# A change to a kernel

A Trainium2 kernel in raw Bass. Each change is traced through the code before it is run; then its result is given, and at the end why.

## The inputs

From the reference program:

~~~python
D_MODEL = 1024
BATCH = 1
SEQ = 1024
DEPTH = 1
HEAD_DIM = 64
N_HEADS_DIL = 8
N_HEADS_SB = 8
DIL_WIDTH = N_HEADS_DIL * HEAD_DIM
SB_WIDTH = N_HEADS_SB * HEAD_DIM
DIL_PATTERNS = ((128, 1), (512, 4), (2048, 16))
BLOCK = 128
ROPE_THETA = 500000.0
ROPE_DIM = HEAD_DIM // 4
N_MEM = 256
N_HEADS_MEM = 4
MEM_HEAD_DIM = 128
MEM_WIDTH = N_HEADS_MEM * MEM_HEAD_DIM
D_FF = -(-(8 * D_MODEL) // (3 * 256)) * 256
IN_COLS = 3 * DIL_WIDTH + 3 * SB_WIDTH + 2 * D_MODEL
RMS_EPS = 1e-6
MAX_POS_OFFSET = 1024
kernel_name = "hybrid_dilated_stickbreak_gated_block"
_drawn_inputs = setup_inputs
def setup_inputs(seed: int = 0) -> dict:
    key = jax.random.key(seed)
    ks = jax.random.split(key, 20)
    def w(k, shape):
        return jax.random.normal(k, shape, jnp.float32) * (shape[-2] ** -0.5)
    def gain(k, shape):
        return 1.0 + 0.01 * jax.random.normal(k, shape, jnp.float32)
    x = jax.random.normal(ks[0], (BATCH, SEQ, D_MODEL), jnp.float32)
    mem = jax.random.normal(ks[1], (BATCH, N_MEM, D_MODEL), jnp.float32)
    offs = jax.random.randint(ks[2], (BATCH, 1), 0, MAX_POS_OFFSET, dtype=jnp.int32)
    positions = offs + jnp.arange(SEQ, dtype=jnp.int32)[None, :]
    return {
        "x": x,
        "mem": mem,
        "positions": positions,
        "g_mix": gain(ks[3], (DEPTH, D_MODEL)),
        "w_in": w(ks[4], (DEPTH, D_MODEL, IN_COLS)),
        "w_up_a": w(ks[5], (DEPTH, DIL_WIDTH, D_MODEL)),
        "w_up_b": w(ks[6], (DEPTH, SB_WIDTH, D_MODEL)),
        "w_out": w(ks[7], (DEPTH, D_MODEL, D_MODEL)),
        "g_mem_q": gain(ks[8], (DEPTH, D_MODEL)),
        "g_mem_kv": gain(ks[9], (DEPTH, D_MODEL)),
        "w_q_mem": w(ks[10], (DEPTH, D_MODEL, MEM_WIDTH)),
        "w_kv_mem": w(ks[11], (DEPTH, D_MODEL, 2 * MEM_WIDTH)),
        "w_o_mem": w(ks[12], (DEPTH, MEM_WIDTH, D_MODEL)),
        "g_ffn": gain(ks[13], (DEPTH, D_MODEL)),
        "w_ffn_gate": w(ks[14], (DEPTH, D_MODEL, D_FF)),
        "w_ffn_up": w(ks[15], (DEPTH, D_MODEL, D_FF)),
        "w_ffn_down": w(ks[16], (DEPTH, D_FF, D_MODEL)),
        "g_final": gain(ks[17], (D_MODEL,)),
    }
def setup_inputs(seed=0):
    import zlib
    import numpy as np
    out = dict(_drawn_inputs(seed))
    spreads = {}
    factors = {'g_mix': 8.0, 'g_mem_q': 8.0, 'g_mem_kv': 8.0, 'g_ffn': 7.79, 'g_final': 5.751}
    for name, (base, spread) in spreads.items():
        noise = np.random.default_rng([zlib.crc32(name.encode()), seed]).standard_normal(out[name].shape)
        drawn = base * np.exp(spread * noise) if base else spread * noise
        out[name] = __import__('jax').numpy.asarray(drawn.astype(out[name].dtype))
    for name, factor in factors.items():
        out[name] = (out[name] * factor).astype(out[name].dtype)
    return out
~~~

## The kernel

This version passes the check below. Parts that the changes do not touch are left out, as marked.

~~~python
from contextlib import ExitStack
import concourse.bass as bass
from concourse import mybir
ALU = mybir.AluOpType
ACT = mybir.ActivationFunctionType
F32 = mybir.dt.float32
F32R = mybir.dt.float32r
I32 = mybir.dt.int32
AX_X = mybir.AxisListType.X
P = 128
T = 1024
D = 1024
KT = D // P
HALF = 512
NB = T // P
HD = 64
PAIRS = 4
NM = 256
MH = 4
FF = 2816
FPAIRS = FF // P // 2
EPS = 1e-6
TINY = -1.0e30
NEG_MAX = -3.0e38
TILES_IN = 10
N_TILES = PAIRS * TILES_IN + KT + KT + MH + 2 * MH + KT // 2 + 6 * FPAIRS
G_MIX, G_MEMQ, G_MEMKV, G_FFN, G_FINAL = (KT * n for n in range(5))
UNITS = 32
ORDER = [(h, (b if h == 0 else NB - 1 - b)) for b in range(NB) for h in range(2)]
LAG = 3
SLOTS = UNITS + 4
class Plan:
    def __init__(self, names, passes, transposes):
        self.names = names
        self.units = {n: 2 * k for k, n in enumerate(names)}
        self.tile = {n: k for k, n in enumerate(m for m in names if m[0] != "T")}
        self.fill = [[] for _ in range(SLOTS)]
        self.end = {}
        todo = [(n, half, p) for n in names for half in range(2) for p in (range(3) if n[0] != "T" else (None,))]
        t_slots = list(transposes)
        for s in range(SLOTS):
            left = passes[s]
            while todo and (left or todo[0][2] is None):
                n, half, p = todo[0]
                if p is None:
                    if t_slots[0] > s:
                        break
                    t_slots.pop(0)
                else:
                    left -= 1
                self.fill[s].append(todo.pop(0))
                if p in (2, None):
                    self.end[(n, half)] = s
        assert not todo and not t_slots
        self.after = {"dve": [[] for _ in range(SLOTS + 3)], "act": [[] for _ in range(SLOTS + 3)]}
        def then(engine, slot, *what):
            self.after[engine][slot].append(what)
        for (n, half), s in self.end.items():
            if n[0] == "T":
                then("act", s + 1, "v_hi", n, half)
                then("dve", s + 1, "v_lo", n, half)
            else:
                then("dve", s + 1, "read", n, half)
        for n in names:
            s = self.end[(n, 1)]
            if n in ("KB", "QB"):
                then("act", s + 2, "hi", n)
                then("dve", s + 3, "lo", n)
            elif n in ("QA", "KA"):
                then("act", s + 2, "swap", n)
                then("dve", s + 3, "rope", n)
                then("act", s + 4, "hi", n)
                then("dve", s + 5, "lo", n)
            elif n[0] == "G":
                then("act", min(s + 2, SLOTS), "store", n)
ROUND = Plan(("KB", "QB", "VB", "G0", "TB", "G1", "QA", "KA", "VA", "G2", "TA", "G3"),
             [2] * 10 + [1] * 4 + [0] + [1] * 4 + [2] * 13 + [0] + [2] * 3, (13, 15, 31, 33))
LAST = Plan(("KB", "QB", "VB", "TB", "G0", "G1", "G2", "G3"),
            [1] * 12 + [2] * 3 + [0] * 3 + [2] * 6 + [1] * 12, (16, 16))
RAW = {"QA": 0, "KA": 1, "VA": 2, "KB": 0, "QB": 1, "VB": 2, "G0": 0, "G1": 1, "G2": 0, "G3": 1}
SPLIT_NUMBER = {"KB": 3, "QB": 4, "QA": 5, "KA": 6, "TB": 3, "TA": 5}
HEAD_UNITS = 8
HEAD_TILES = 3
def blk(n, size=P):
    return slice(n * size, (n + 1) * size)
def build(nc, xT, memT, positions, gains, weights, ident_d, rope_d, bias_d, mask_d, outT):
    with ExitStack() as ctx:
        gates_d = nc.dram_tensor("gates_scratch", [2 * KT, P, T], F32, kind="Internal").ap()
        o_d = nc.dram_tensor("o_scratch", [KT, P, T], F32, kind="Internal").ap()
        def sem(name):
            return ctx.enter_context(nc.semaphore(name))
        def keep(name, shape, dt):
            return ctx.enter_context(nc.sbuf_tensor(name, shape, dt))
        stage = keep("w_stage", [P, 2, KT * P], F32)
        w_hi = keep("w_hi", [P, 2, KT * P], F32R)
        w_lo = keep("w_lo", [P, 2, KT * P], F32R)
        n_hi = keep("n_hi", [P, KT, T], F32R)
        n_lo = keep("n_lo", [P, KT, T], F32R)
        rms = keep("rms", [P, T], F32)
        ident = keep("ident", [P, P], F32)
        mean_w = keep("mean_w", [P, P], F32)
        gain = keep("gain", [P, 5 * KT], F32)
        eps_col = keep("eps_col", [P, 1], F32)
        rope_c = keep("rope_c", [P, 2], F32)
        stat = keep("stat", [P, 4, 4], F32)
        def phase(*tensors):
            with ExitStack() as p:
                return [p.enter_context(nc.sbuf_tensor(n, s, d)) for n, s, d in tensors]
# ... lines 109 to 113 left out
        (sin_t, cos_t, qkA_q_hi, qkA_q_lo, qkA_k_hi, qkA_k_lo, qkB_q_hi, qkB_q_lo, qkB_k_hi,
         qkB_k_lo, vA, vB, pt_hi, pt_lo, rows, e_row, r_row, raw, swap, bias_A, mask_B,
         o_low, o_sum) = phase(
            ("sin_m", [P, T], F32), ("cos_m", [P, T], F32),
            *[(f"qk{n}", [P, T], F32R) for n in range(8)],
            ("vA", [P, NB, 2, 2, HD], F32R), ("vB", [P, NB, 2, 2, HD], F32R),
            ("pt_hi", [P, T], F32R), ("pt_lo", [P, T], F32R),
            ("rows", [P, 4, T], F32), ("e_row", [P, 2, T], F32), ("r_row", [P, T], F32),
            ("raw", [P, 3, T], F32), ("swap", [P, T], F32),
            ("bias_A", [P, T], F32), ("mask_B", [P, P], F32),
            ("o_low", [HD, 2, P], F32), ("o_sum", [HD, 2, P], F32))
        qk = {"A": (qkA_q_hi, qkA_q_lo, qkA_k_hi, qkA_k_lo), "B": (qkB_q_hi, qkB_q_lo, qkB_k_hi, qkB_k_lo)}
        v_of = {"A": vA, "B": vB}
# ... lines 127 to 143 left out
        ps = ctx.enter_context(nc.psum_tensor("ps", [P, 8, HALF], F32))
# ... lines 145 to 156 left out
        swap_in, rope_done = [sem("swap_q"), sem("swap_k")], sem("rope_done")
        qk_hi_s, qk_lo_s, vt_hi_s = sem("qk_hi"), sem("qk_lo"), sem("vt_hi")
        gate_out = [sem("gate_out0"), sem("gate_out1")]
        logits_full, logits_free = sem("logits_full"), sem("logits_free")
        max_ready, exp_ready, pA_ready, pB_ready = sem("max_ready"), sem("exp_ready"), sem("pA_ready"), sem("pB_ready")
        abs_ready, soft_ready, arg_ready = sem("abs_ready"), sem("soft_ready"), sem("arg_ready")
        pt_full, pt_hi_s, pt_lo_s, av_full = sem("pt_full"), sem("pt_hi_s"), sem("pt_lo_s"), sem("av_full")
        o_low_s, o_sum_s, o_out = sem("o_low_s"), sem("o_sum_s"), [sem("o_out0"), sem("o_out1")]
        o_in, o_hi_s, o_lo_s = [sem("o_in0"), sem("o_in1")], sem("o_hi_s"), sem("o_lo_s")
        g_in, g_ready = [sem("g_in0"), sem("g_in1")], sem("g_ready")
# ... lines 167 to 178 left out
        B_MIX = 2
        B_ROUND = B_MIX + HEAD_UNITS
        BANKS_ROUND = 2 * len(ROUND.names)
        B_GATED = B_ROUND + (PAIRS - 1) * BANKS_ROUND + 2 * len(LAST.names)
        B_OUT = B_GATED + 4 * KT
        B_QM = B_OUT + 2 * KT
        B_KV = B_QM + 2 * MH
        B_OM = B_KV + 2 * MH
        B_FF = B_OM + 2 * KT
        B_FF_LOOP = B_FF + 8
        B_END = B_FF_LOOP + 24 * (FPAIRS - 1)
        W_GATED = PAIRS * TILES_IN
        W_OUT = W_GATED + KT
        W_QM = W_OUT + KT
        W_KV = W_QM + MH
        W_OM = W_KV + 2 * MH
        W_FF = W_OM + KT // 2
        W_FF_LOOP = W_FF + 4
        W_END = W_FF_LOOP + 6 * (FPAIRS - 1)
        assert W_END + 2 == N_TILES
        def apart(eng):
            eng.nop(nofuse=True)
# ... lines 201 to 217 left out
        def _(pool):
            def split(b, loaded, tile_free, number):
                pool.wait_ge(w_in_s[b], loaded)
                if tile_free is not None:
                    pool.wait_ge(w_begun, tile_free)
                apart(pool)
                pool.tensor_scalar(w_hi[:, b, :], stage[:, b, :], 1.0, 1.0, ALU.mult, ALU.mult).then_inc(w_rounded, 1)
                pool.wait_ge(w_rounded, number)
                pool.tensor_tensor(w_lo[:, b, :], stage[:, b, :], w_hi[:, b, :].bitcast(F32),
                                   ALU.subtract).then_inc(w_split, 1)
# ... lines 228 to 233 left out
        def _(pe):
            def passes(bank, units, mv_hi, mv_lo, which, ks, first, last):
                n = 0
                total = len(which) * len(ks)
                for p in which:
                    w = w_lo if p == 2 else w_hi
                    mv = mv_lo if p == 1 else mv_hi
                    for k in ks:
                        b, c = units(k)
                        ins = pe.matmul(bank, w[:, b, c:c + P], mv(k), start=(first and n == 0),
                                        stop=(last and n == total - 1))
                        if n == 0:
                            lead = ins
                        n += 1
                return lead, ins
            def begin_tile(number):
                pe.wait_ge(w_split, number)
            def product(bank, b, half, which=(0, 1, 2), hi=None, lo=None):
                hi, lo = hi or n_hi, lo or n_lo
                return passes(bank, lambda k: (b, k * P), lambda k: hi[:, k, blk(half, HALF)],
                              lambda k: lo[:, k, blk(half, HALF)], which, range(KT), which[0] == 0, which[-1] == 2)
            def mean(number):
                pe.wait_ge(summed, number)
                for half in range(2):
                    pe.matmul(ps[:, 6 + half, :], mean_w[:], rms[:, blk(half, HALF)], start=True,
                              stop=True).then_inc(mean_full, 1)
# ... lines 260 to 265 left out
            def unit_pass(tile_number, buffer, half, p, banks_read):
                if p == 0:
                    if half == 0:
                        begin_tile(tile_number)
                    pe.wait_ge(bank_free, banks_read)
                lead, last = product(ps[:, half, :], buffer, half, (p,))
                if p == 0 and half == 0:
                    lead.then_inc(w_begun, 1)
                if p == 2:
                    last.then_inc(bank_full, 1)
            def v_transposes(first_bank, unit, half, v_read):
                pe.wait_ge(bank_free, first_bank + (unit - 1))
                pe.wait_ge(bank_free, v_read)
                for n in range(4):
                    ins = pe.transpose(ps[:, half, blk(n)], raw[:, 2, blk(half * 4 + n)], ident[:])
                ins.then_inc(bank_full, 1)
            def round_(i, plan):
                base = i * UNITS
                bank = i * BANKS_ROUND + B_ROUND
                def logits(u):
                    m = "AB"[u // 16]
                    hd, qb = ORDER[u % 16]
                    q_hi, q_lo, k_hi, k_lo = qk[m]
                    if u == 0:
                        pe.wait_ge(qk_lo_s, i * 4 + 2)
                    if u == 16:
                        pe.wait_ge(qk_lo_s, i * 4 + 4)
                    if u:
                        pe.wait_ge(logits_free, base + u)
                    hs = slice(hd * HD, (hd + 1) * HD)
                    width = (qb + 1) * P
                    for c in range(0, width, HALF):
                        w = min(HALF, width - c)
                        for n, (a, b) in enumerate(((q_hi, k_hi), (q_hi, k_lo), (q_lo, k_hi))):
                            ins = pe.matmul(ps[:, 2 + c // HALF, 0:w], a[hs, blk(qb)], b[hs, c:c + w],
                                            start=(n == 0), stop=(n == 2))
                    ins.then_inc(logits_full, 1)
                def transposes(u):
                    if u < 16:
                        pe.wait_ge(pA_ready, i * 16 + (u + 1))
                    else:
                        pe.wait_ge(pB_ready, i * 16 + (u - 15))
                    if u:
                        pe.wait_ge(pt_lo_s, base + u)
                    for kb in range(ORDER[u % 16][1] + 1):
                        ins = pe.transpose(ps_t[:, blk(kb)], rows[:, u % 4, blk(kb)], ident[:])
                    ins.then_inc(pt_full, 1)
                def attend(u):
                    hd, qb = ORDER[u % 16]
                    v = v_of["AB"[u // 16]]
                    if u == 0:
                        pe.wait_ge(bank_free, bank)
                    if u == 16:
                        pe.wait_ge(bank_free, bank + (plan.units["TB"] + 2))
                    pe.wait_ge(pt_lo_s, base + (u + 1))
                    if u >= 2:
                        pe.wait_ge(o_sum_s, base + (u - 1))
                    n = 0
                    for kb in range(qb + 1):
                        for part in (pt_hi, pt_lo):
                            ins = pe.matmul(ps[:, 6 + u % 2, 0:P], v[:, kb, hd, :, :].rearrange("p a d -> p (a d)"),
                                            part[:, blk(kb)], start=(n == 0), stop=(n == 2 * qb + 1))
                            n += 1
                    ins.then_inc(av_full, 1)
                for s in range(SLOTS):
                    if s < UNITS:
                        logits(s)
                    if 0 <= s - LAG < UNITS:
                        transposes(s - LAG)
                    for name, half, p in plan.fill[s]:
                        unit = plan.units[name] + half
                        if p is None:
                            v_transposes(bank, unit, half, bank + (plan.units["V" + name[1]] + 2))
                        else:
                            tile = HEAD_TILES + plan.tile[name]
                            unit_pass(i * TILES_IN + (tile + 1), tile % 2, half, p, bank + (unit - 1))
                    if 0 <= s - LAG < UNITS:
                        attend(s - LAG)
            for tile in range(3):
                for half in range(2):
                    for p in range(3):
                        unit_pass(tile + 1, tile % 2, half, p, B_MIX + max(0, 2 * tile + half - 1))
            for half in range(2):
                v_transposes(B_MIX, 6 + half, half, B_MIX + 6)
            with pe.Fori(0, PAIRS - 1) as i:
                round_(i, ROUND)
            round_(PAIRS - 1, LAST)
            pe.wait_ge(o_lo_s, KT)
            pe.wait_ge(bank_free, B_GATED)
            with pe.Fori(0, KT // 2) as i:
                for b in range(2):
                    begin_tile(i * 2 + (W_GATED + b + 1))
                    for c in range(4):
                        half, m = c // 2, c % 2
                        n = 4 * b + c
                        pe.wait_ge(bank_free, i * 8 + (B_GATED + n - 3))
                        lead, last = passes(
                            ps[:, n % 4, :], lambda k: (b, k * P), lambda k: n_hi[:, k, blk(half, HALF)],
                            lambda k: n_lo[:, k, blk(half, HALF)], (0, 1, 2), range(4 * m, 4 * m + 4), True, True)
                        if c == 0:
                            lead.then_inc(w_begun, 1)
                        last.then_inc(bank_full, 1)
            pe.wait_ge(m_lo_s, 2 * KT)
            with pe.Fori(0, KT // 2) as i:
                for b in range(2):
                    begin_tile(i * 2 + (W_OUT + b + 1))
                    for half in range(2):
                        n = 2 * b + half
# ... lines 374 to 396 left out
            for t in range(2 * MH):
# ... lines 398 to 403 left out
                else:
                    for mt in range(2):
                        n = 0
                        for a, w in ((mg_hi, w_hi), (mg_lo, w_hi), (mg_hi, w_lo)):
                            for k in range(KT):
                                last = pe.matmul(bank[:, blk(mt)], a[:, k, blk(mt)], w[:, t % 2, blk(k)],
                                                 start=(n == 0), stop=(n == 3 * KT - 1))
                                if mt == 0 and n == 0:
                                    lead = last
                                n += 1
# ... lines 414 to 418 left out
            MU = MH * NB
# ... lines 420 to 463 left out
            def wide(b, start, ring_at):
                for half in range(2):
                    pe.wait_ge(bank_free, start + (half - 3))
                    lead, last = product(ps[:, ring_at + half, :], b, half)
                    if half == 0:
                        lead.then_inc(w_begun, 1)
                    last.then_inc(bank_full, 1)
            def down(tile, buffer, start, ring_at):
                for n in range(KT):
# ... lines 473 to 475 left out
                    for half in range(2):
                        c = 2 * n + half
                        pe.wait_ge(bank_free, start + (c - 3))
                        lead, last = passes(
# ... lines 480 to 482 left out
                            (0, 1, 2), range(2), True, True)
                        if n % 4 == 0 and half == 0:
                            lead.then_inc(w_begun, 1)
                        last.then_inc(bank_full, 1)
# ... lines 487 to 505 left out
        def _(act):
            steps = [0]
            def step(ins, base=0):
                steps[0] += 1
                ins.then_inc(act_step, 1)
                act.wait_ge(act_step, base + steps[0])
# ... lines 512 to 514 left out
            def factors(number):
                if number == 1:
                    act.wait_ge(bank_free, B_MIX)
                else:
                    act.wait_ge(rms_raw, number - 1)
                step(act.activation(rms[:], rms[:], ACT.Ln))
                act.activation(rms[:], rms[:], ACT.Exp, scale=-0.5).then_inc(rms_ready, 1)
# ... lines 522 to 531 left out
            act.activation(sin_t[:], rnd[:, 0, :], ACT.Sin).then_inc(sin_ready, 1)
            act.wait_ge(ang_ready, 2)
            act.activation(cos_t[:], rnd[:, 1, :], ACT.Sin).then_inc(sin_ready, 1)
            act.wait_ge(sin_ready, 2)
            act.dma_start(bias_A[:], bias_d).then_inc(bias_in, 16)
            act.dma_start(mask_B[:], mask_d).then_inc(bias_in, 16)
            act.preload_act_table_set("natural_log_exp_and_others")
            def swap_dma(n, src):
                for head in (0, HD):
                    for to, of in ((0, 8), (8, 0)):
                        act.dma_start(swap[head + to:head + to + 8, :], raw[head + of:head + of + 8, src, :]
                                      ).then_inc(swap_in[n], 16)
            def round_hi(name):
                m, which = name[1], name[0]
                act.activation(qk[m][0 if which == "Q" else 2][:], raw[:, RAW[name], :], ACT.Copy).then_inc(qk_hi_s, 1)
            def v_hi(m, half, bank_filled):
                act.wait_ge(bank_full, bank_filled)
                act.activation(v_of[m][:, blk(half, 4), :, 0, :],
                               ps[:, half, :].rearrange("p (n h d) -> p n h d", n=4, h=2), ACT.Copy
                               ).then_inc(vt_hi_s, 1)
            for n, name in enumerate(("QA", "KA")):
                act.wait_ge(bank_free, B_MIX + 2 * n + 2)
                swap_dma(n, n)
                act.wait_ge(rope_done, n + 1)
                round_hi(name)
            for half in range(2):
                v_hi("A", half, B_MIX + 6 + half + 1)
            def round_(i, plan):
                base = i * UNITS
                bank = i * BANKS_ROUND + B_ROUND
                for s in range(SLOTS + 1):
                    u = s
                    if 16 <= u < UNITS:
                        width = (ORDER[u % 16][1] + 1) * P
                        act.wait_ge(logits_full, base + (u + 1))
                        act.activation(rows[:, u % 4, 0:width], ps_rows[:, 0:width], ACT.Copy, scale=HD ** -0.5
                                       ).then_inc(logits_free, 1)
                    u = s - LAG - 1
                    if 0 <= u < UNITS:
                        act.wait_ge(av_full, base + (u + 1))
                        if u >= 2:
                            act.wait_ge(o_sum_s, base + (u - 1))
                        act.activation(o_low[:, u % 2, :], ps[HD:P, 6 + u % 2, 0:P], ACT.Copy).then_inc(o_low_s, 1)
                    u = s - LAG
                    if 0 <= u < UNITS:
                        width = (ORDER[u % 16][1] + 1) * P
                        act.wait_ge(pt_full, base + (u + 1))
                        act.activation(pt_hi[:, 0:width], ps_t[:, 0:width], ACT.Copy).then_inc(pt_hi_s, 1)
                    u = s - 2
                    if 16 <= u < UNITS:
                        row = rows[:, u % 4, 0:(ORDER[u % 16][1] + 1) * P]
                        act.wait_ge(arg_ready, i * 16 + (u - 15))
                        act.activation(row, row, ACT.Exp).then_inc(pB_ready, 1)
                    u = s
                    if u < UNITS:
                        width = (ORDER[u % 16][1] + 1) * P
                        if u < 16:
                            row = rows[:, u % 4, 0:width]
                            c = u % 4
                            act.wait_ge(max_ready, i * 16 + (u + 1))
                            act.activation(row, row, ACT.Exp, scale=HD ** -0.5, bias=stat[:, 1, c:c + 1],
                                           accum_out=stat[:, 2, c:c + 1]).then_inc(exp_ready, 1)
                        else:
                            e = e_row[:, u % 2, 0:width]
                            act.wait_ge(abs_ready, i * 16 + (u - 15))
                            act.activation(e, e, ACT.Exp).then_inc(act_step, 1)
                            act.wait_ge(act_step, i * 16 + (STEPS_ACT + u - 15))
                            act.activation(e, e, ACT.Ln, bias=1.0).then_inc(soft_ready, 1)
                    for what, name, *rest in plan.after["act"][s]:
                        unit = plan.units[name]
                        if what == "v_hi":
                            v_hi(name[1], rest[0], bank + (unit + rest[0] + 1))
                        elif what == "swap":
                            act.wait_ge(bank_free, bank + (unit + 2))
                            swap_dma(RAW[name], RAW[name])
                        elif what == "hi":
                            if name[1] == "A":
                                act.wait_ge(rope_done, i * 2 + (3 + RAW[name]))
                            else:
                                act.wait_ge(bank_free, bank + (unit + 2))
                            round_hi(name)
                        elif what == "store":
                            m = int(name[1])
                            act.wait_ge(bank_free, bank + (unit + 2))
                            act.dma_start(gates_d[bass.ds(i * 4 + m, 1), :, :].rearrange("o p n -> p (o n)"),
                                          raw[:, RAW[name], :]).then_inc(gate_out[m % 2], 16)
                    u = s - LAG - 2
                    if 0 <= u < UNITS:
                        store_o(i, u)
            def store_o(i, u):
                hd, qb = ORDER[u % 16]
                act.wait_ge(o_sum_s, i * UNITS + (u + 1))
                dst = o_d[bass.ds(i + 4 * (u // 16), 1), hd * HD:(hd + 1) * HD, blk(qb)].rearrange("o p n -> p (o n)")
                act.dma_start(dst, o_sum[:, u % 2, :]).then_inc(o_out[u % 2], 16)
            STEPS_ACT = steps[0]
            with act.Fori(0, PAIRS - 1) as i:
                round_(i, ROUND)
            round_(PAIRS - 1, LAST)
            steps[0] += PAIRS * 16
            for b in range(2):
                act.wait_ge(o_out[b], PAIRS * UNITS // 2 * 16)
                act.wait_ge(gate_out[b], PAIRS * 2 * 16)
            act.wait_ge(o_sum_s, PAIRS * UNITS)
            act.wait_ge(bank_full, B_GATED)
            act.wait_ge(bank_free, B_GATED)
            def load_o(k):
                act.dma_start(o_stage[:, k % 2, :], o_d[k]).then_inc(o_in[k % 2], 16)
            def load_gates(j, b):
                for g, at in ((g_a, 0), (g_b, KT)):
                    act.dma_start(g[:, b, :], gates_d[bass.ds(j + at, 1), :, :].rearrange("o p n -> p (o n)")
                                  ).then_inc(g_in[b], 16)
            load_o(0)
            load_o(1)
            load_gates(0, 0)
            load_gates(1, 1)
            for k in range(KT):
                act.wait_ge(o_in[k % 2], 16 * (k // 2 + 1))
                act.activation(n_hi[:, k, :], o_stage[:, k % 2, :], ACT.Copy).then_inc(o_hi_s, 1)
                if 1 <= k < KT - 1:
                    act.wait_ge(o_lo_s, k)
                    load_o(k + 1)
            act.preload_act_table(ACT.Sigmoid)
            def gated(i, more):
                for b in range(2):
                    act.wait_ge(g_in[b], i * 32 + 32)
                    for g in (g_a, g_b):
                        act.activation(g[:, b, :], g[:, b, :], ACT.Sigmoid).then_inc(g_ready, 1)
                    for half in range(2):
                        act.wait_ge(y_ready, i * 4 + (2 * b + half + 1))
                        apart(act)
                        act.activation(m_hi[:, bass.ds(i * 2 + b, 1), blk(half, HALF)].rearrange("p o n -> p (o n)"),
                                       y_a[:, half, :], ACT.Copy).then_inc(m_hi_s, 1)
                    if more:
                        load_gates(i * 2 + (b + 2), b)
# ... lines 666 to 674 left out
            def next_operand(j, number, g, banks):
                act.wait_ge(bank_free, banks)
                hj = h[:, j, :] if isinstance(j, int) else h[:, bass.ds(j, 1), :].rearrange("p o n -> p (o n)")
                nj = n_hi[:, j, :] if isinstance(j, int) else n_hi[:, bass.ds(j, 1), :].rearrange("p o n -> p (o n)")
                gj = gain[:, g + j:g + j + 1] if isinstance(j, int) else gain[:, bass.ds(j + g, 1)]
                apart(act)
                act.activation(nj, hj, ACT.Copy, scale=gj).then_inc(nhi_ready, 1)
                act.wait_ge(summed, number + KT)
                apart(act)
                act.activation(sq[:], hj, ACT.Square).then_inc(squared, 1)
# ... lines 685 to 688 left out
            def q_round(t):
                act.wait_ge(bank_free, B_QM + 2 * t + 2)
                act.activation(qm_hi[:, t, :], q_t[:], ACT.Copy).then_inc(qm_hi_s, 1)
# ... lines 692 to 712 left out
            MU = MH * NB
# ... lines 714 to 735 left out
            def hidden(f, gate_out_of_psum, number):
                act.wait_ge(bank_free, gate_out_of_psum)
                act.activation(g_f[:, f, :], g_f[:, f, :], ACT.Silu).then_inc(silu_ready, 1)
                act.wait_ge(hidden_ready, number)
                act.activation(a_hi[:, f, :], u_f[:, f, :], ACT.Copy).then_inc(a_hi_s, 1)
# ... lines 741 to 755 left out
        def _(dve):
            steps = [0]
            def step(ins, base=0):
                steps[0] += 1
                ins.then_inc(dve_step, 1)
                dve.wait_ge(dve_step, base + steps[0])
            def flat(ap):
                return ap.rearrange("p o n -> p (o n)")
            def raw_factors(number):
                dve.wait_ge(mean_full, 2 * number - 2)
                dve.tensor_scalar(rms[:], flat(ps[:, 6:8, :]), EPS, None, ALU.add).then_inc(rms_raw, 1)
            dve.memset(mean_w[:], 1.0 / D)
            step(dve.memset(rms[:], 0.0))
            dve.wait_ge(const_in, 48)
            for k in range(KT):
                dve.wait_ge(nhi_ready, k + 1)
                dve.scalar_tensor_tensor(n_lo[:, k, :], x_f[:, k, :], gain[:, G_MIX + k:G_MIX + k + 1],
                                         n_hi[:, k, :].bitcast(F32), ALU.mult, ALU.subtract).then_inc(nlo_ready, 1)
                dve.wait_ge(squared, k + 1)
                if k:
                    dve.wait_ge(summed, k)
                dve.tensor_tensor(rms[:], rms[:], sq0[:, k % 2, :], ALU.add).then_inc(summed, 1)
            dve.wait_ge(bank_full, 2)
            for half in range(2):
                dve.tensor_scalar(rms[:, blk(half, HALF)], ps[:, half, :], EPS, None, ALU.add).then_inc(bank_free, 1)
            dve.wait_ge(pos_in, 16)
            step(dve.tensor_copy(ang[:], pos_i[:]))
            step(dve.tensor_scalar(ang[:], ang[:], rope_c[:, 0:1], None, ALU.mult))
            big = 12582912.0
            step(dve.tensor_scalar(rnd[:, 0, :], ang[:], 0.15915494309189535, big, ALU.mult, ALU.add))
            step(dve.tensor_scalar(rnd[:, 0, :], rnd[:, 0, :], -big, None, ALU.add))
            for part in (6.28125, 0.0019350051879882812, 3.0199159819390456e-07):
                step(dve.scalar_tensor_tensor(ang[:], rnd[:, 0, :], -part, ang[:], ALU.mult, ALU.add))
            pi = 3.1415925
            step(dve.tensor_scalar(ang[:], ang[:], pi, -pi, ALU.min, ALU.max))
            step(dve.scalar_tensor_tensor(rnd[:, 1, :], ang[:], -1.0, ang[:], ALU.mult, ALU.max))
            dve.tensor_scalar(rnd[:, 0, :], ang[:], rope_c[:, 1:2], None, ALU.mult).then_inc(ang_ready, 1)
            dve.tensor_scalar(rnd[:, 1, :], rnd[:, 1, :], -1.0, pi / 2, ALU.mult, ALU.add).then_inc(ang_ready, 1)
            dve.wait_ge(sin_ready, 2)
            step(dve.memset(swap[:], 0.0))
            dve.wait_ge(bias_in, 32)
            dve.wait_ge(rms_ready, 1)
            def read_out(name, half, bank_unit):
                dve.wait_ge(bank_full, bank_unit + 1)
                dve.tensor_tensor(raw[:, RAW[name], blk(half, HALF)], ps[:, half, :], rms[:, blk(half, HALF)],
                                  ALU.mult).then_inc(bank_free, 1)
            def lo_part(name, number, filled):
                dst, hi = qk[name[1]][1 if name[0] == "Q" else 3], qk[name[1]][0 if name[0] == "Q" else 2]
                dve.wait_ge(bank_free, filled)
                dve.wait_ge(qk_hi_s, number)
                dve.tensor_tensor(dst[:], raw[:, RAW[name], :], hi[:].bitcast(F32), ALU.subtract).then_inc(qk_lo_s, 1)
            def rope(src, swapped, follow):
                dve.wait_ge(swap_in[src], swapped)
                follow(dve.tensor_tensor(swap[:], swap[:], sin_t[:], ALU.mult))
                follow(dve.tensor_tensor(raw[:, src, :], raw[:, src, :], cos_t[:], ALU.mult))
                dve.tensor_tensor(raw[:, src, :], raw[:, src, :], swap[:], ALU.add).then_inc(rope_done, 1)
            def v_lo(m, half, number):
                v = v_of[m]
                dve.wait_ge(vt_hi_s, number)
                dve.tensor_tensor(v[:, blk(half, 4), :, 1, :],
                                  ps[:, half, :].rearrange("p (n h d) -> p n h d", n=4, h=2),
                                  v[:, blk(half, 4), :, 0, :].bitcast(F32), ALU.subtract).then_inc(bank_free, 1)
            read_out("QA", 0, B_MIX)
            read_out("QA", 1, B_MIX + 1)
            read_out("KA", 0, B_MIX + 2)
            rope(0, 64, step)
            read_out("KA", 1, B_MIX + 3)
            lo_part("QA", 1, B_MIX + 2)
            read_out("VA", 0, B_MIX + 4)
            rope(1, 64, step)
            read_out("VA", 1, B_MIX + 5)
            lo_part("KA", 2, B_MIX + 4)
            for half in range(2):
                v_lo("A", half, half + 1)
            def round_(i, plan, links):
                base = i * UNITS
                bank = i * BANKS_ROUND + B_ROUND
                local = [0]
                def link(ins):
                    local[0] += 1
                    ins.then_inc(dve_step, 1)
                    dve.wait_ge(dve_step, i * LINKS + (steps[0] + local[0]))
                for s in range(SLOTS + 2):
                    u = s
                    if u < UNITS:
                        width = (ORDER[u % 16][1] + 1) * P
                        row = rows[:, u % 4, 0:width]
                        c = u % 4
                        if u < 16:
                            dve.wait_ge(logits_full, base + (u + 1))
                            apart(dve)
                            dve.tensor_tensor_reduce(
                                out=row, in0=ps_rows[:, 0:width], in1=bias_A[:, T - width:T], scale=1.0,
                                scalar=NEG_MAX, op0=ALU.add, op1=ALU.max, accum_out=stat[:, 0, c:c + 1]
                            ).then_inc(logits_free, 1)
                            dve.wait_ge(logits_free, base + (u + 1))
                            dve.tensor_scalar(stat[:, 1, c:c + 1], stat[:, 0, c:c + 1], -HD ** -0.5, None, ALU.mult
                                              ).then_inc(max_ready, 1)
                        else:
                            dve.wait_ge(logits_free, base + (u + 1))
                            link(dve.tensor_tensor(row[:, width - P:width], row[:, width - P:width], mask_B[:], ALU.add))
                            dve.scalar_tensor_tensor(e_row[:, u % 2, 0:width], row, -1.0, row, ALU.mult, ALU.min
                                                     ).then_inc(abs_ready, 1)
                    u = s - LAG - 1
                    if 0 <= u < UNITS:
                        dve.wait_ge(o_low_s, base + (u + 1))
                        if u >= 2:
                            dve.wait_ge(o_out[u % 2], i * (UNITS // 2 * 16) + (u // 2) * 16)
                        dve.tensor_tensor(o_sum[:, u % 2, :], ps[0:HD, 6 + u % 2, 0:P], o_low[:, u % 2, :],
                                          ALU.add).then_inc(o_sum_s, 1)
                    u = s - LAG
                    if 0 <= u < UNITS:
                        width = (ORDER[u % 16][1] + 1) * P
                        dve.wait_ge(pt_hi_s, base + (u + 1))
                        dve.tensor_tensor(pt_lo[:, 0:width], ps_t[:, 0:width], pt_hi[:, 0:width].bitcast(F32),
                                          ALU.subtract).then_inc(pt_lo_s, 1)
                    u = s - 1
                    if 0 <= u < 16:
                        width = (ORDER[u % 16][1] + 1) * P
                        c = u % 4
                        dve.wait_ge(exp_ready, i * 16 + (u + 1))
                        link(dve.reciprocal(stat[:, 3, c:c + 1], stat[:, 2, c:c + 1]))
                        row = rows[:, u % 4, 0:width]
                        dve.tensor_scalar(row, row, stat[:, 3, c:c + 1], None, ALU.mult).then_inc(pA_ready, 1)
                    if 16 <= u < UNITS:
                        width = (ORDER[u % 16][1] + 1) * P
                        row, c_row, e = rows[:, u % 4, 0:width], r_row[:, 0:width], e_row[:, u % 2, 0:width]
                        if u > 16:
                            dve.wait_ge(arg_ready, i * 16 + (u - 16))
                        link(dve.tensor_scalar(c_row, row, 0.0, None, ALU.max))
                        dve.wait_ge(soft_ready, i * 16 + (u - 15))
                        link(dve.tensor_tensor_scan(c_row[:, ::-1], c_row[:, ::-1], e[:, ::-1], 0.0, ALU.add, ALU.add))
                        dve.tensor_tensor(row, row, c_row, ALU.subtract).then_inc(arg_ready, 1)
                    for what, name, *rest in plan.after["dve"][s]:
                        unit = plan.units[name]
                        if what == "v_lo":
                            v_lo(name[1], rest[0], i * 4 + (SPLIT_NUMBER[name] + rest[0]))
                        elif what == "rope":
                            rope(RAW[name], i * 64 + 128, link)
                        elif what == "lo":
                            lo_part(name, i * 4 + SPLIT_NUMBER[name], bank + (unit + 2))
                        elif what == "read":
                            if rest[0] == 0 and name in (("QA", "KA") if plan is ROUND else ("G2", "G3")):
                                dve.wait_ge(gate_out[RAW[name]], i * 32 + 16)
                            read_out(name, rest[0], bank + (unit + rest[0]))
                assert local[0] == links
                for b in range(2):
                    dve.wait_ge(gate_out[b], i * 32 + 32)
                    dve.wait_ge(o_out[b], i * (UNITS // 2 * 16) + UNITS // 2 * 16)
            LINKS = 16 + 3 * 16 + 4
            with dve.Fori(0, PAIRS - 1) as i:
                round_(i, ROUND, LINKS)
            round_(PAIRS - 1, LAST, LINKS - 4)
            steps[0] += PAIRS * LINKS - 4
            for k in range(KT):
                dve.wait_ge(o_hi_s, k + 1)
                dve.tensor_tensor(n_lo[:, k, :], o_stage[:, k % 2, :], n_hi[:, k, :].bitcast(F32), ALU.subtract
                                  ).then_inc(o_lo_s, 1)
            def column(t, j):
                return t[:, j, :] if isinstance(j, int) else flat(t[:, bass.ds(j, 1), :])
            GATED_LINKS = 4
            with dve.Fori(0, KT // 2) as i:
                for b in range(2):
                    j = i * 2 + b
                    for half in range(2):
                        n = 4 * b + 2 * half
                        ya, yb = y_a[:, half, :], y_b[:, half, :]
                        count = i * 4 + (2 * b + half + 1)
                        if half == 0:
                            dve.wait_ge(g_ready, i * 4 + (2 * b + 2))
                        dve.wait_ge(bank_full, i * 8 + (B_GATED + n + 1))
                        dve.tensor_tensor(ya, ps[:, n % 4, :], g_a[:, b, blk(half, HALF)], ALU.mult).then_inc(bank_free, 1)
                        dve.wait_ge(bank_full, i * 8 + (B_GATED + n + 2))
                        dve.tensor_tensor(yb, ps[:, (n + 1) % 4, :], g_b[:, b, blk(half, HALF)], ALU.mult).then_inc(bank_free, 1)
                        dve.wait_ge(bank_free, i * 8 + (B_GATED + n + 2))
                        dve.tensor_tensor(ya, ya, yb, ALU.add).then_inc(y_ready, 1)
                        dve.wait_ge(m_hi_s, count)
                        hi = flat(m_hi[:, bass.ds(j, 1), blk(half, HALF)])
                        lo = flat(m_lo[:, bass.ds(j, 1), blk(half, HALF)])
                        dve.tensor_tensor(lo, ya, hi.bitcast(F32), ALU.subtract).then_inc(m_lo_s, 1)
            def add_product(j, bank, start):
                for half in range(2):
                    dve.wait_ge(bank_full, start + (half + 1))
                    hj = (h[:, j, blk(half, HALF)] if isinstance(j, int)
                          else flat(h[:, bass.ds(j, 1), blk(half, HALF)]))
                    dve.tensor_tensor(hj, ps[:, bank + half, :], hj, ALU.add).then_inc(bank_free, 1)
            def next_operand(j, number, g, start):
                dve.wait_ge(bank_free, start + 2)
                dve.wait_ge(nhi_ready, number + (KT + 1))
                gj = gain[:, bass.ds(j + g, 1)]
                dve.scalar_tensor_tensor(column(n_lo, j), column(h, j), gj, column(n_hi, j).bitcast(F32),
                                         ALU.mult, ALU.subtract).then_inc(nlo_ready, 1)
                dve.wait_ge(squared, number + (KT + 1))
                dve.wait_ge(summed, number + KT)
                dve.tensor_tensor(rms[:], rms[:], sq[:], ALU.add).then_inc(summed, 1)
# ... lines 951 to 989 left out
            MU = MH * NB
# ... lines 991 to 1024 left out
            def half_out(dst, unit, bank):
                for half in range(2):
                    dve.wait_ge(bank_full, unit + (half + 1))
                    dve.tensor_tensor(dst[:, blk(half, HALF)], ps[:, bank + half, :], rms[:, blk(half, HALF)],
                                      ALU.mult).then_inc(bank_free, 1)
            def hidden(f, unit, bank, number):
                half_out(u_f[:, f, :], unit, bank)
                dve.wait_ge(bank_free, unit + 2)
                dve.wait_ge(silu_ready, number)
                dve.tensor_tensor(u_f[:, f, :], u_f[:, f, :], g_f[:, f, :], ALU.mult).then_inc(hidden_ready, 1)
                dve.wait_ge(a_hi_s, number)
                dve.tensor_tensor(a_lo[:, f, :], u_f[:, f, :], a_hi[:, f, :].bitcast(F32), ALU.subtract
                                  ).then_inc(a_lo_s, 1)
# ... lines 1038 to 1059 left out
def tiles(w, cols):
    k, n = w.shape
    return w.reshape(k // P, P, n // cols, cols).transpose(2, 1, 0, 3).reshape(n // cols, P, k // P * cols)
def weight_stream(np, w_in, w_up_a, w_up_b, w_out, w_q_mem, w_kv_mem, w_o_mem, w_ffn_gate, w_ffn_up, w_ffn_down):
    w = tiles(w_in, P)
    out = []
    place = {"QA": 0, "KA": 4, "VA": 8, "QB": 12, "KB": 16, "VB": 20}
    out += [w[place[n]] for n in ("QA", "KA", "VA")]
    for i in range(PAIRS):
        for n in (ROUND if i < PAIRS - 1 else LAST).names:
            if n[0] == "G":
                out.append(w[24 + 4 * i + int(n[1])])
# ... lines 1072 to 1080 left out
    def down(pair):
        rows = w_ffn_down[pair * 2 * P:(pair + 1) * 2 * P]
        return list(tiles(rows, HALF))
# ... lines 1084 to 1102 left out
def kernel(**inputs):
# ... lines 1104 to 1106 left out
    a = {n: np.asarray(v) for n, v in inputs.items()}
    layer = {n: a[n][0] for n in a if n.startswith(("w_", "g_")) and n != "g_final"}
    gains = [layer["g_mix"], layer["g_mem_q"], layer["g_mem_kv"], layer["g_ffn"], a["g_final"]]
    ident, rope, bias, mask = constants(np)
# ... lines 1111 to 1120 left out
    args = [nc.dram_tensor(f"{n}_in", v.shape, mybir.dt.from_np(v.dtype), kind="ExternalInput").ap()
            for n, v in arrays.items()]
    out = nc.dram_tensor("out_t", (KT, P, T), F32, kind="ExternalOutput").ap()
# ... lines 1124 to 1127 left out
~~~

## The check

Each version is built for the chip and then run in the instruction-level simulator with its race detector on. The run must end, and the outputs must be finite and agree with the reference within bounds. A version can fail by a data race, a semaphore race, a deadlock, NaN or inf, wrong values, a read of memory that it has not written, or a refusal by the build. The simulator fills memory that was never written with NaN and refuses most reads of bytes that still belong to an earlier tile.

## Change 1, to the kernel above

~~~diff
--- before.py
+++ after.py
@@ -73,8 +73,8 @@
                 then("dve", s + 5, "lo", n)
             elif n[0] == "G":
                 then("act", min(s + 2, SLOTS), "store", n)
-ROUND = Plan(("KB", "QB", "VB", "G0", "TB", "G1", "QA", "KA", "VA", "G2", "TA", "G3"),
-             [2] * 10 + [1] * 4 + [0] + [1] * 4 + [2] * 13 + [0] + [2] * 3, (13, 15, 31, 33))
+ROUND = Plan(("KB", "QB", "VB", "G0", "TB", "VA", "G1", "TA", "QA", "KA", "G2", "G3"),
+             [2] * 10 + [1] * 4 + [0] + [1] * 4 + [2] * 4 + [0] + [2] * 12, (13, 15, 22, 24))
 LAST = Plan(("KB", "QB", "VB", "TB", "G0", "G1", "G2", "G3"),
             [1] * 12 + [2] * 3 + [0] * 3 + [2] * 6 + [1] * 12, (16, 16))
 RAW = {"QA": 0, "KA": 1, "VA": 2, "KB": 0, "QB": 1, "VB": 2, "G0": 0, "G1": 1, "G2": 0, "G3": 1}
@@ -330,6 +330,8 @@
                 for s in range(SLOTS):
                     if s < UNITS:
                         logits(s)
+                    if 0 <= s - LAG - 1 < UNITS:
+                        attend(s - LAG - 1)
                     if 0 <= s - LAG < UNITS:
                         transposes(s - LAG)
                     for name, half, p in plan.fill[s]:
@@ -339,8 +341,6 @@
                         else:
                             tile = HEAD_TILES + plan.tile[name]
                             unit_pass(i * TILES_IN + (tile + 1), tile % 2, half, p, bank + (unit - 1))
-                    if 0 <= s - LAG < UNITS:
-                        attend(s - LAG)
             for tile in range(3):
                 for half in range(2):
                     for p in range(3):
@@ -559,14 +559,14 @@
             def round_(i, plan):
                 base = i * UNITS
                 bank = i * BANKS_ROUND + B_ROUND
-                for s in range(SLOTS + 1):
+                for s in range(SLOTS + 2):
                     u = s
                     if 16 <= u < UNITS:
                         width = (ORDER[u % 16][1] + 1) * P
                         act.wait_ge(logits_full, base + (u + 1))
                         act.activation(rows[:, u % 4, 0:width], ps_rows[:, 0:width], ACT.Copy, scale=HD ** -0.5
                                        ).then_inc(logits_free, 1)
-                    u = s - LAG - 1
+                    u = s - LAG - 2
                     if 0 <= u < UNITS:
                         act.wait_ge(av_full, base + (u + 1))
                         if u >= 2:
@@ -615,9 +615,10 @@
                             act.wait_ge(bank_free, bank + (unit + 2))
                             act.dma_start(gates_d[bass.ds(i * 4 + m, 1), :, :].rearrange("o p n -> p (o n)"),
                                           raw[:, RAW[name], :]).then_inc(gate_out[m % 2], 16)
-                    u = s - LAG - 2
+                    u = s - LAG - 3
                     if 0 <= u < UNITS:
                         store_o(i, u)
+                store_o(i, UNITS - 1)
             def store_o(i, u):
                 hd, qb = ORDER[u % 16]
                 act.wait_ge(o_sum_s, i * UNITS + (u + 1))
@@ -629,8 +630,8 @@
             round_(PAIRS - 1, LAST)
             steps[0] += PAIRS * 16
             for b in range(2):
-                act.wait_ge(o_out[b], PAIRS * UNITS // 2 * 16)
-                act.wait_ge(gate_out[b], PAIRS * 2 * 16)
+                act.wait_ge(o_out[b], PAIRS * UNITS // 2 * 16 + 16)
+                act.wait_ge(gate_out[b], PAIRS * 2 * 16 + 16)
             act.wait_ge(o_sum_s, PAIRS * UNITS)
             act.wait_ge(bank_full, B_GATED)
             act.wait_ge(bank_free, B_GATED)
@@ -793,6 +794,11 @@
             dve.tensor_scalar(rnd[:, 1, :], rnd[:, 1, :], -1.0, pi / 2, ALU.mult, ALU.add).then_inc(ang_ready, 1)
             dve.wait_ge(sin_ready, 2)
             step(dve.memset(swap[:], 0.0))
+            for b in range(2):
+                dve.memset(o_sum[:, b, :], 0.0).then_inc(o_out[b], 16)
+                dve.memset(raw[:, b, 0:1], 0.0).then_inc(gate_out[b], 16)
+            for b in range(2):
+                dve.wait_ge(gate_out[b], 16)
             dve.wait_ge(bias_in, 32)
             dve.wait_ge(rms_ready, 1)
             def read_out(name, half, bank_unit):
@@ -856,11 +862,10 @@
                             link(dve.tensor_tensor(row[:, width - P:width], row[:, width - P:width], mask_B[:], ALU.add))
                             dve.scalar_tensor_tensor(e_row[:, u % 2, 0:width], row, -1.0, row, ALU.mult, ALU.min
                                                      ).then_inc(abs_ready, 1)
-                    u = s - LAG - 1
+                    u = s - LAG - 2
                     if 0 <= u < UNITS:
                         dve.wait_ge(o_low_s, base + (u + 1))
-                        if u >= 2:
-                            dve.wait_ge(o_out[u % 2], i * (UNITS // 2 * 16) + (u // 2) * 16)
+                        dve.wait_ge(o_out[u % 2], i * (UNITS // 2 * 16) + (u // 2 + 1) * 16)
                         dve.tensor_tensor(o_sum[:, u % 2, :], ps[0:HD, 6 + u % 2, 0:P], o_low[:, u % 2, :],
                                           ALU.add).then_inc(o_sum_s, 1)
                     u = s - LAG
@@ -895,13 +900,15 @@
                         elif what == "lo":
                             lo_part(name, i * 4 + SPLIT_NUMBER[name], bank + (unit + 2))
                         elif what == "read":
+                            if rest[0] == 0 and name[0] == "G" and (plan is ROUND or name in ("G0", "G1")):
+                                split_of = {"G0": "KB", "G1": "QB", "G2": "QA", "G3": "KA"}[name]
+                                dve.wait_ge(qk_lo_s, i * 4 + SPLIT_NUMBER[split_of])
+                            if rest[0] == 0 and name in ("KB", "QB"):
+                                dve.wait_ge(gate_out[RAW[name]], i * 32 + 16)
                             if rest[0] == 0 and name in (("QA", "KA") if plan is ROUND else ("G2", "G3")):
-                                dve.wait_ge(gate_out[RAW[name]], i * 32 + 16)
+                                dve.wait_ge(gate_out[RAW[name]], i * 32 + 32)
                             read_out(name, rest[0], bank + (unit + rest[0]))
                 assert local[0] == links
-                for b in range(2):
-                    dve.wait_ge(gate_out[b], i * 32 + 32)
-                    dve.wait_ge(o_out[b], i * (UNITS // 2 * 16) + UNITS // 2 * 16)
             LINKS = 16 + 3 * 16 + 4
             with dve.Fori(0, PAIRS - 1) as i:
                 round_(i, ROUND, LINKS)
~~~

### Trace

1. The hunks in order.
 - `ROUND` is reordered; its pass list and transpose slots change (banks 0 and 1, `raw`, `bank_full`, `bank_free`).
 - PE `attend` moves from the end of slot u+3 to slot u+4, ahead of `transposes` (banks 6 and 7, `pt_hi`, `pt_lo`).
 - The ACT loop grows to `SLOTS + 2`, and `o_low` moves to slot u+5.
 - ACT `store_o` uses `u = s - LAG - 3`, and `store_o(i, UNITS - 1)` is added after the loop (`o_sum`, `o_d`, `o_out`).
 - The final ACT waits on `o_out` and `gate_out` rise by 16.
 - DVE memsets on `o_sum` and `raw` seed `o_out` and `gate_out` with 16.
 - DVE `o_sum` moves to slot u+5, and its `o_out` wait becomes unconditional.
 - Reads of KB, QB and G gain waits, QA and KA wait for 32 more per round, and the waits at the end of the round go.

2. Plan length and totals. The list has 10+4+1+4+4+1+12 = 36 entries and sums to 20+4+4+8+24 = 60, which is 10 projections times 6 passes. The ends are KB 1,2; QB 4,5; VB 7,8; G0 10,13; TB 13,15; VA 17,19; G1 21,22; TA 22,24; QA 25,26; KA 28,29; G2 31,32; G3 34,35. Both assertions hold. The latest follow-up is slot 36, inside every loop.

3. Can the new plan deadlock on banks 0 and 1? A unit waits `bank + (unit - 1)`, so it starts no earlier than one slot after the end of unit-2. TA0 starts at 22 and G1 half 0 ended at 21. TA1 starts at 24 and G1 half 1 ended at 22. QA0 starts at 24 and TA0 ended at 22. QA1 starts at 25 and TA1 ended at 24. DVE slot 25 needs only the logits and transposes of PE slot 25, which precede its fill. In slot 23 the DVE list holds G1 half 1 before TA0, as `self.end` was filled, so `bank_free` counts in unit order. No cycle appears.

4. `raw[:, 2]`: does VA overwrite VB before TB reads it? The VA0 read waits for `bank_full` at bank+11, and TB1 gives bank+10 earlier on PE. The Trainium skill's TensorE page says matmuls start and complete in program order. Closed. For `vA`, `attend(15)` is at PE slot 19 and TA0 is at slot 22, so `v_hi` follows it through `bank_full`.

5. `raw[:, 0]` and `raw[:, 1]`. With the seed, `gate_out[0]` is 16+32i when KB waits `i * 32 + 16`, and 32+32i after G0 is stored, which QA waits for. The next store, G2, depends on QA having been read. G2 waits for QA's `qk_lo_s` number 5, at slot 31, before its read at 32. G3 waits for KA's, at slot 34, before its read at 35. The `gate_out[1]` counts match in the same way. In `LAST`, G0 and G1 wait for KB and QB, and G2 and G3 for the stores of G0 and G1.

6. Rope and swap. QA swaps at ACT slot 28, ropes at 29 and rounds at 30; KA swaps at 31. The ACT wait on `rope_done` before rounding QA separates the two uses of `swap`. Split numbers 3, 4, 5, 6 follow the new order KB, QB, QA, KA. `LINKS` is still 16+48+4.

7. The attend move. PE issues `attend(u-1)` before `transposes(u)`, and ACT writes `pt_hi` only after `pt_full` of u, so the old parts are already read. `attend(31)` is at slot 35. `attend(u)` waits for `o_sum(u-2)`, at DVE slot u+3, which PE slot u+2 feeds. At a round boundary `attend(0)` waits `bank_free` at bank. The last such increment is G3's read at DVE slot 36, after `o_sum(31)` in the same slot. Banks 6 and 7 are free then.

8. The seeds. The memsets follow `sin_ready` 2 and the `nhi_ready` and `squared` waits, so the printed ACT reads of the earlier phase are over. A `tensor_tensor` writing `o_sum` comes only after `o_out` reaches 16. The DVE memset on SBUF is legal. The Trainium skill asks for compute increments of 1, and for a DMA semaphore that is 0 at its first DMA use; this seed departs from both. No printed line shows either being refused, so it remains a risk.

9. Now the stores, counted. `for s in range(SLOTS + 2)` runs s = 0..37. With `u = s - LAG - 3`, s = 6 stores unit 0, s = 20 stores unit 14, s = 36 stores unit 30 and s = 37 stores 37-6 = 31. Does the line after the loop then supply a missing unit? It does not: `store_o(i, UNITS - 1)` stores unit 31 again. The old loop ended at s = 36 with 36-5 = 31 and had no extra line.

10. What orders the two stores of unit 31? Each runs `act.wait_ge(o_sum_s, i * UNITS + (u + 1))`, already met for the second, then `act.dma_start(dst, o_sum[:, u % 2, :]).then_inc(o_out[u % 2], 16)`. The second DMA follows the first directly. Nothing waits for `o_out` between them. Both write the same `o_d` slice: head 1, block 0 of pair i. The Trainium skill's DMA page says that two DMAs on one queue are not ordered and only the completion semaphore orders them. The data is identical, but this is two unordered writes to the same DRAM bytes at the end of round 0, on every schedule.

11. Does the count absorb the extra? `o_out[1]` gets 17 increments of 16 per round: 16+272 = 288 after round 0. In round 1, unit 1 on DVE waits 256+16 = 272. If the first of the pair fills that count, the duplicate may still be reading `o_sum[:, 1, :]` when DVE overwrites it. If both are in flight, partial increments of the two can meet the wait together. Unit 3 then waits 288, already reached by the duplicate, so the store of unit 1 in round 1 is not awaited. The removed end-of-round wait is no help.

12. At the end ACT waits for 4*256+16 = 1040 on `o_out[1]`, but its full total is 16+4*272 = 1104. The last four odd stores can be outstanding while `load_o` reads `o_d`. They write `o_d[7]`, which the first `load_o` calls do not read.

13. Weighing. Plan, banks, attend and gate counts close. The duplicated store is certain: it first gives two unordered writes of one DRAM slice, then `o_sum` overwrites not ordered against store reads. The shared `o_out[1]` waits also look like a semaphore race, but they come a round later. If the detector took same-queue DMAs as ordered, the `o_sum` overwrite against the duplicate or an unawaited store would still be a data race. The forecast is a data race, with a semaphore race as the nearest alternative.

Verdict before the run: it fails with a data race (chance of passing: 6 in 100).

### Result

The version failed with a data race.

~~~text
RaceCondition: Single-core race (core 0)
WRITE(o_scratch) without proper synchronization with prior op WRITE(o_scratch) that updates o_out1 to 272, but this WRITE only waited on o_out1 >= 256. Both are SDMA packets (numbered per (queue, engine) ring, over the whole run, in the order their producers registered them): prior is packets on HWDGE queue of Activation (qActDynamicHW) engines 0,1,2,3,4,5,6,7,8,9,10,11,12,13,14,15 (#57 on engine 0); current is packets on HWDGE queue of Activation (qActDynamicHW) engines 0,1,2,3,4,5,6,7,8,9,10,11,12,13,14,15 (#58 on engine 0): same ring (engine 0), but no packet from #57 up to (not including)  [cut]
Prior Instruction I-5797 : ACT DMACopy out=[dt.float32@o_scratch_set:R[Activation_tmp_5795][[1024, 64], [1, 128]], R64[Activation_bcreg1_lo:Activation_bcreg1_hi]] in=[dt.float32@o_sum_set+128:[[256, 64], [1, 128]], R64[Activation_bcreg1_lo:Activation_bcreg1_hi]] queue=qActDynamicHW mode=Copy oob_is_err=True cce_op=AluOpType.bypass single_packet=False ant_dge_precooked=False  update:S[o_out1]+=16
Current Instruction I-5799 : ACT DMACopy wait:S[o_sum_s]>=R[Activation_tmp_5683] out=[dt.float32@o_scratch_set:R[Activation_tmp_5795][[1024, 64], [1, 128]], R64[Activation_bcreg1_lo:Activation_bcreg1_hi]] in=[dt.float32@o_sum_set+128:[[256, 64], [1, 128]], R64[Activation_bcreg1_lo:Activation_bcreg1_hi]] queue=qActDynamicHW mode=Copy oob_is_err=True cce_op=AluOpType.bypass single_packet=False ant_dge_precooked=False  update:S[o_out1]+=16
~~~

## Trying a fix

Step 10 already found this fault. I-5797 and I-5799 are the two ACT stores of unit 31 into `o_scratch`, packets #57 and #58, whose `o_out1` counts 272 and 256 fit round 0. The printed message is cut. `store_o(i, UNITS - 1)` must go; the loop stores each unit once.

~~~diff
--- before.py
+++ after.py
@@ -619,5 +619,4 @@
                     if 0 <= u < UNITS:
                         store_o(i, u)
-                store_o(i, UNITS - 1)
             def store_o(i, u):
                 hd, qb = ORDER[u % 16]
~~~

Each round then stores units 0 to 31 once, at ACT slots 6 to 37. `o_out[1]` gains 256 per round, so round 1 waits for 272 = 16 + 256 and the last wait of 1040 counts every store. The removed DVE waits are covered by `o_out`, `gate_out` and `qk_lo_s`. The remaining risk is a fault past round 0 that the race hid, mainly at the round boundary or in `LAST`. The recounted waits make a pass likely. Chance of passing: 89 in 100.

The patched version passed the check.

The pass confirms that, in the simulator, one store per unit suffices and that the new plan, attend slots and counts hold through all rounds; nothing was run on a chip. The patch cures the fault and gives up no part of the change and no overlap. The seeds and the removed end-of-round waits passed only together with the rest, so no run tested one alone. The printed lines show no second place to mend.

## Why change 1 failed

The deciding rule is on the Trainium skill's DMA page: DMAs on one queue are not ordered in their writes, and only the completion semaphore orders them. Before the change, `u = s - LAG - 2` reached 31 on the loop's last trip, s = 36, with no call after it, so each round wrote each slice of `o_d` once and no two stores of a round needed an order for their writes to `o_d`.

On a chip the two writes carry equal bytes. The surplus 16 per round, however, lets DVE reuse `o_sum` before a store has read it. Wrong output is therefore possible (not run).

The trace in hindsight. The forecast was right. Step 9 decided it, and step 10 named the pair that the message reports. One phrase of step 1 is false: the `gate_out` wait of QA and KA rises from `i * 32 + 16` to `i * 32 + 32`, which is 16 more and not 32 more per round; step 5 uses the right count. Steps 11 and 12 recount correctly, and the follow-on faults of step 11 are absent from the patched version, whose total on `o_out[1]` is 16 + 1024 = 1040. The pass also settles, for the simulator only, the plan, attend and gate counts of steps 2 to 7 and the build's acceptance of the seeds in step 8. On a chip the seeds stay open, since the skill asks for a semaphore at 0 at its first DMA use. Step 8 rests partly on left-out ACT lines, for the earlier reads of that memory.

To carry over. When a pipelined store is moved to a later slot and an epilogue call is added, compute the unit of the loop's last trip before accepting the call. A repeated DMA with no wait for the first one's completion makes an unordered second write, and its increment also shifts every later count on its semaphore.
